# Transformer layer: dilated three-group attention, merge, output projection, convolved gated FFN

A Trainium2 kernel in Tile, and a series of changes to it. Each change is traced through the code, then its result is given.

The kernel normalizes `x` into a high part `hh` and a low part `hl`, so that projections run as three F32R matmuls. Forty-eight attention blocks (six units of eight) each project q, k and v from the `w` tiles of pool `pw` and apply a softmax with its maximum; units 0, 1, 3 and 4 keep partial results in DRAM tiles `ud`, which units 2 and 5 merge with their own into `od` (the last block's part stays in SBUF). Every step up to the feed-forward part is entered in `plan` with a time, and the list is emitted in order of time and then of entry; PE, Activation, DVE and Pool follow that order, while DMAs on `nc.sync`, the `x1` loads apart, are scheduled automatically. After the last block's `project`, `second_phase` closes `pw` and opens `pb` on the same side for the output projection and the `x1` residual rows. The feed-forward part then streams `w_up` and `w_down` through small rings.

## The inputs

The reference program's inputs, by name, type and shape:

~~~text
x: float32 [1, 1024, 1024]
mixer_norm: float32 [1, 1024]
ffn_norm: float32 [1, 1024]
attn_w_in: float32 [1, 1024, 4608]
attn_q_gain: float32 [1, 3, 64]
attn_k_gain: float32 [1, 3, 64]
attn_w_out: float32 [1, 512, 1024]
conv_w_in: float32 [0, 1024, 2048]
conv_b_in: float32 [0, 2048]
conv_dw_w: float32 [0, 31, 1024]
conv_dw_b: float32 [0, 1024]
conv_ln_g: float32 [0, 1024]
conv_ln_b: float32 [0, 1024]
conv_w_out: float32 [0, 1024, 1024]
conv_b_out: float32 [0, 1024]
hgrn_w_in: float32 [0, 1024, 4096]
hgrn_lb_logits: float32 [1, 1024]
hgrn_norm_g: float32 [0, 1024]
hgrn_w_out: float32 [0, 1024, 1024]
ffn_w_up: float32 [1, 1024, 5632]
ffn_conv_w: float32 [1, 3, 5632]
ffn_conv_b: float32 [1, 5632]
ffn_w_down: float32 [1, 2816, 1024]
~~~

## The kernel

This version passes the check below.

~~~python
from contextlib import ExitStack
import concourse.bass as bass
import concourse.tile as tile
from concourse import mybir
from concourse.masks import make_identity
from concourse._compat import with_exitstack
F32 = mybir.dt.float32
F32R = mybir.dt.float32r
I32 = mybir.dt.int32
AF = mybir.ActivationFunctionType
ALU = mybir.AluOpType
AX = mybir.AxisListType
PSUM = bass.MemoryType.PSUM
DRAM = bass.MemoryType.DRAM
P = 128
S = 1024
D = 1024
KT = D // P
NH = 8
DH = 64
GW = NH * DH
DIL = (1, 4, 16)
F = 2816
NF = F // P
EPS = 1e-6
NEG = -1e30
WA = 11
WB = 10
LA = 2
T0 = 4
T = [-.55, 1.1, 1.2, 2.7, 3.05, 5.05, 6.5, 7.5, 7.6, 8.5, 9.5, 8.6]
@with_exitstack
def trunk(ctx: ExitStack, tc: tile.TileContext, x, mixer_norm, ffn_norm, w_in, q_gain, k_gain,
          w_out, w_up, conv_w, conv_b, w_down, out):
    nc = tc.nc
    const = ctx.enter_context(tc.tile_pool(name="const", bufs=1))
    hh = const.tile([P, KT, S], F32R, name="hh")
    hl = const.tile([P, KT, S], F32R, name="hl")
    ident = const.tile([P, P], F32, name="ident")
    make_identity(nc, ident)
    gbc = const.tile([P, D], F32, name="gbc")
    half = const.tile([P, 8], F32, name="half")
    nc.gpsimd.memset(half, -0.5)
    mask = const.tile([P, 2, P], F32, name="mask")
    nc.gpsimd.memset(mask, 0.0)
    nc.gpsimd.affine_select(out=mask[:, 0], in_=mask[:, 0], compare_op=ALU.is_ge, fill=NEG, base=0,
                            pattern=[[1, P]], channel_multiplier=-1)
    nc.gpsimd.affine_select(out=mask[:, 1], in_=mask[:, 1], compare_op=ALU.is_ge, fill=NEG, base=0,
                            pattern=[[-1, P]], channel_multiplier=1)
    mask2 = const.tile([P, P], F32, name="mask2")
    par = const.tile([P, P], I32, name="par")
    nc.gpsimd.iota(par, pattern=[[1, P]], base=0, channel_multiplier=1)
    nc.vector.tensor_scalar(par, par, 1, None, op0=ALU.bitwise_and)
    nc.vector.tensor_scalar(mask2, par, NEG, None, op0=ALU.mult)
    nc.gpsimd.affine_select(out=mask2, in_=mask2, compare_op=ALU.is_ge, fill=NEG, base=0,
                            pattern=[[-1, P]], channel_multiplier=1)
    gains = const.tile([P, 6], F32, name="gains")
    cw = const.tile([P, 4, 2 * NF], F32, name="cw")
    grow = const.tile([6, P], F32, name="grow")
    dram = ctx.enter_context(tc.tile_pool(name="dram", bufs=1, space=DRAM))
    ud = {(g, hf): dram.tile([S, 264], F32, name=f"ud{g}{hf}") for g in range(3) for hf in range(2)}
    od = dram.tile([S, GW], F32, name="od")
    small = ctx.enter_context(tc.tile_pool(name="small", bufs=4))
    def rstd(ss, n, count):
        t = small.tile([P, 8], F32, name="ms")
        r = small.tile([P, 8], F32, name="rs")
        nc.gpsimd.tensor_scalar(t[:, :n], ss, 1.0 / count, EPS, op0=ALU.mult, op1=ALU.add)
        nc.gpsimd.tensor_tensor(r[:, :n], t[:, :n], half[:, :n], op=ALU.pow)
        return r[:, :n]
    pw = tc.tile_pool(name="pw", bufs=1, side="left", reuse_waits="tile")
    AW = pw.__enter__()
    pa = tc.tile_pool(name="pa", bufs=1, side="right", reuse_waits="tile")
    A = pa.__enter__()
    ppa = tc.tile_pool(name="ppa", bufs=1, space=PSUM, reuse_waits="tile")
    PA = ppa.__enter__()
    class Normed:
        def __init__(self, i, xt):
            self.i, self.xt = i, xt
            self.n = A.tile([P, D], F32, name="xn", tag="sm", bufs=2)
            ss = small.tile([P, 1], F32, name="ss1")
            nc.scalar.activation(self.n, xt, AF.Square, accum_out=ss)
            self.r = rstd(ss, 1, D)
        def scale(self):
            nc.vector.scalar_tensor_tensor(self.n, self.xt, self.r, gbc, op0=ALU.mult, op1=ALU.mult)
        def turn(self, q):
            pt = PA.tile([P, 4, P], F32, name="xT", tag="s", bufs=2)
            for j in range(4):
                kt = 4 * q + j
                nc.tensor.transpose(pt[:, j], self.n[:, kt * P:(kt + 1) * P], ident)
            dst = (slice(None), slice(4 * q, 4 * q + 4), slice(self.i * P, (self.i + 1) * P))
            nc.scalar.copy(hh[dst], pt)
            nc.vector.tensor_sub(hl[dst], pt, hh[dst].bitcast(F32))
    def toks(g, t, c):
        if g == 0:
            return t[..., c * P:(c + 1) * P]
        if g == 1:
            r, b = divmod(c, 2)
            return t[..., b * 512 + r:(b + 1) * 512:4]
        return t[..., c::8]
    def rows(g, t, c):
        if g == 0:
            return t[c * P:(c + 1) * P, :]
        if g == 1:
            r, b = divmod(c, 2)
            return t[b * 512:(b + 1) * 512, :].rearrange("(n r) c -> r n c", r=4)[r]
        return t.rearrange("(n r) c -> r n c", r=8)[c]
    units = [(0, 0), (1, 0), (2, 0), (1, 1), (2, 1), (0, 1)]
    last = {2: 0, 5: 1}
    Ws = {}
    def load_x(i):
        xt = A.tile([P, D], F32, name="xt", tag="wraw", bufs=4)
        nc.sync.dma_start(xt, x[i * P:(i + 1) * P, :])
        return xt
    def load_w(u, kt):
        g, hf = units[u]
        raw = AW.tile([P, 3, 256], F32, name="raw", bufs=3)
        src = w_in[kt * P:(kt + 1) * P, g * 3 * GW:(g + 1) * 3 * GW]
        nc.sync.dma_start(raw, src.rearrange("p (t c) -> p t c", t=3)[:, :, hf * 256:(hf + 1) * 256])
        w = AW.tile([P, 2, 768], F32R, name="w", bufs=WA)
        rv = raw.rearrange("p t c -> p (t c)")
        nc.scalar.copy(w[:, 0], rv)
        (nc.vector if kt % 2 else nc.gpsimd).tensor_sub(w[:, 1], rv, w[:, 0].bitcast(F32))
        Ws[u, kt] = w
    class Block:
        def __init__(self, u, n):
            self.u = u
            self.g, self.hf = units[u]
            self.c = n
            self.has_prev = n > 0 if self.g == 0 else self.g == 1 and n % 2 == 1
            self.prev = None
            self.pT = {}
        def project(self, k):
            if k == 0:
                self.qk = PA.tile([P, 512], F32, name="qk", bufs=2)
            if k == 2:
                self.vp = PA.tile([P, 256], F32, name="vp", bufs=1)
            if k < KT:
                a, b = toks(self.g, hh[:, k], self.c), toks(self.g, hl[:, k], self.c)
                w = Ws[self.u, k]
                nc.tensor.matmul(self.qk, a, w[:, 0, :512], start=k == 0, stop=False)
                nc.tensor.matmul(self.qk, a, w[:, 1, :512], start=False, stop=False)
                nc.tensor.matmul(self.qk, b, w[:, 0, :512], start=False, stop=k == KT - 1)
            k -= 2
            if k >= 0:
                a, b = toks(self.g, hh[:, k], self.c), toks(self.g, hl[:, k], self.c)
                w = Ws[self.u, k]
                nc.tensor.matmul(self.vp, a, w[:, 0, 512:], start=k == 0, stop=False)
                nc.tensor.matmul(self.vp, a, w[:, 1, 512:], start=False, stop=False)
                nc.tensor.matmul(self.vp, b, w[:, 0, 512:], start=False, stop=k == KT - 1)
        def norm(self):
            sq = A.tile([P, 512], F32, name="sq", bufs=1)
            nc.scalar.activation(sq, self.qk, AF.Square)
            ss = small.tile([P, 8], F32, name="ss8")
            nc.vector.tensor_reduce(ss, sq.rearrange("p (h d) -> p h d", d=DH), axis=AX.X, op=ALU.add)
            self.r = rstd(ss, 8, DH)
        def scale(self):
            self.qn = A.tile([P, 8, DH], F32, name="qn", bufs=2)
            nc.vector.tensor_tensor(self.qn, self.qk.rearrange("p (h d) -> p h d", d=DH),
                                    self.r[:, :, None].to_broadcast([P, 8, DH]), op=ALU.mult)
        def values(self):
            self.v = v = A.tile([P, 4, 2, DH], F32R, name="v", bufs=4)
            vv = self.vp.rearrange("p (h d) -> p h d", h=4)
            nc.scalar.copy(v[:, :, 0], vv)
            nc.vector.tensor_sub(v[:, :, 1], vv, v[:, :, 0].bitcast(F32))
        def kept(self):
            self.kT = kT = A.tile([P, 2, 2, 2 * P], F32R, name="kT", bufs=3)
            if self.has_prev:
                for z in range(2):
                    nc.gpsimd.tensor_copy(kT[:, z, :, :P], self.prev.kT[:, z, :, P:])
        def heads_T(self):
            g = self.g
            tr = PA.tile([P, 4, P], F32, name="tr", tag="tr", bufs=2)
            for j in range(4):
                nc.tensor.transpose(tr[:, j], self.qn[:, 2 * j:2 * j + 2], ident)
            self.qT = qT = A.tile([P, 2, 2, P], F32R, name="qT", bufs=2)
            kT = self.kT
            gq, gk = gains[:, g:g + 1], gains[:, 3 + g:4 + g]
            nc.scalar.activation(qT[:, 0], tr[:, 0:2], AF.Copy, scale=gq)
            nc.vector.scalar_tensor_tensor(qT[:, 1], tr[:, 0:2], gq, qT[:, 0].bitcast(F32),
                                           op0=ALU.mult, op1=ALU.subtract)
            kc = kT[:, :, :, P:]
            nc.scalar.activation(kc[:, 0], tr[:, 2:4], AF.Copy, scale=gk)
            nc.vector.scalar_tensor_tensor(kc[:, 1], tr[:, 2:4], gk, kc[:, 0].bitcast(F32),
                                           op0=ALU.mult, op1=ALU.subtract)
        def scores(self):
            g, hf, c = self.g, self.hf, self.c
            self.lo = lo = 0 if self.has_prev else P
            self.nk = 2 if self.has_prev else 1
            sc = [PA.tile([P, 2, 2 * P], F32, name=f"s{e}", tag="s", bufs=2) for e in range(2)]
            for p in range(2):
                for n, (zq, zk) in enumerate(((0, 0), (0, 1), (1, 0))):
                    for e in range(2):
                        hd = slice(e * DH, (e + 1) * DH)
                        nc.tensor.matmul(sc[e][:, p, lo:], self.qT[hd, zq, p], self.kT[hd, zk, p, lo:],
                                         start=n == 0, stop=n == 2)
            if self.u not in last:
                st = A.tile([P, 264], F32, name="ust", bufs=2)
            else:
                self.mt = A.tile([P, 3, 264], F32, name="mt", bufs=2)
                for z, gg in enumerate([gg for gg in range(3) if gg != g]):
                    nc.sync.dma_start(self.mt[:, z], rows(g, ud[gg, hf], c))
                st = self.mt[:, 2]
            self.st = st
            self.sm = sm = A.tile([P, 4, 2 * P], F32, name="sm", tag="sm", bufs=2)
            m = mask.rearrange("p a b -> p (a b)")[:, lo:] if g < 2 else mask2
            for h in range(4):
                p, e = divmod(h, 2)
                nc.vector.tensor_tensor_reduce(
                    out=sm[:, h, lo:], in0=sc[e][:, p, lo:], in1=m, op0=ALU.add, op1=ALU.min,
                    scale=-1.0, scalar=3e38, accum_out=st[:, 256 + h:257 + h])
                nc.scalar.activation(sm[:, h, lo:], sm[:, h, lo:], AF.Exp, scale=-1.0,
                                     bias=st[:, 256 + h:257 + h], accum_out=st[:, 260 + h:261 + h])
        def weights_T(self, p):
            lo, nk = self.lo, self.nk
            pt = PA.tile([P, 2, nk, P], F32, name="pt", tag="tr", bufs=2)
            for e in range(2):
                for j in range(nk):
                    nc.tensor.transpose(pt[:, e, j], self.sm[:, 2 * p + e, lo + j * P:lo + (j + 1) * P],
                                        ident)
            self.pT[p] = pT = A.tile([P, 2, 2, nk, P], F32R, name="pT", tag="pt", bufs=2)
            nc.scalar.copy(pT[:, 0], pt)
            nc.vector.tensor_sub(pT[:, 1], pt, pT[:, 0].bitcast(F32))
        def attend(self, p):
            g, hf, c = self.g, self.hf, self.c
            nk, pT, st = self.nk, self.pT[p], self.st
            vs = (self.prev.v, self.v) if self.has_prev else (self.v,)
            if p == 0:
                self.uo = PA.tile([P, 4, 2, DH], F32, name="u", bufs=1)
            uo = self.uo
            for e in range(2):
                h = 2 * p + e
                for j in range(nk):
                    nc.tensor.matmul(uo[:, h], pT[:, 0, e, j], vs[j][:, h],
                                     start=j == 0, stop=False)
                    nc.tensor.matmul(uo[:, h, 0], pT[:, 1, e, j], vs[j][:, h, 0],
                                     start=False, stop=j == nk - 1)
            if p == 0:
                return
            nc.vector.tensor_reduce(st[:, 0:256].rearrange("p (h d) -> p h d", h=4),
                                    uo.rearrange("p h z d -> p h d z"), axis=AX.X, op=ALU.add)
            if self.u in last:
                self.merge()
            else:
                nc.sync.dma_start(rows(g, ud[g, hf], c), st)
        def merge_weights(self):
            if self.u not in last:
                return
            mt = self.mt
            nm = small.tile([P, 4], F32, name="nm")
            neg, sums = mt[:, :, 256:260], mt[:, :, 260:264]
            nc.vector.tensor_reduce(nm, neg.rearrange("p g h -> p h g"), axis=AX.X, op=ALU.min)
            e = small.tile([P, 3, 4], F32, name="e")
            nc.vector.tensor_tensor(e, nm[:, None, :].to_broadcast([P, 3, 4]), neg, op=ALU.subtract)
            nc.scalar.activation(e, e, AF.Exp)
            z3 = small.tile([P, 3, 4], F32, name="z3")
            nc.gpsimd.tensor_tensor(z3, e, sums, op=ALU.mult)
            z = small.tile([P, 4], F32, name="z")
            nc.gpsimd.tensor_add(z, z3[:, 0], z3[:, 1])
            nc.gpsimd.tensor_add(z, z, z3[:, 2])
            self.e, self.z = e, z
        def merge_others(self):
            if self.u not in last:
                return
            mt = self.mt
            rz = small.tile([P, 4], F32, name="rz")
            nc.vector.reciprocal(rz, self.z)
            self.f = f = small.tile([P, 3, 4], F32, name="f")
            nc.gpsimd.tensor_tensor(f, self.e, rz[:, None, :].to_broadcast([P, 3, 4]), op=ALU.mult)
            self.o3 = o3 = A.tile([P, 2, 4, DH], F32, name="o3", bufs=1)
            for gg in range(2):
                nc.gpsimd.tensor_tensor(o3[:, gg], mt[:, gg, 0:256].rearrange("p (h d) -> p h d", h=4),
                                        f[:, gg, :, None].to_broadcast([P, 4, DH]), op=ALU.mult)
            nc.gpsimd.tensor_add(o3[:, 0], o3[:, 0], o3[:, 1])
        def merge(self):
            hf = self.hf
            o = A.tile([P, 4, DH], F32, name="o", bufs=2)
            nc.vector.tensor_tensor(o, self.st[:, 0:256].rearrange("p (h d) -> p h d", h=4),
                                    self.f[:, 2, :, None].to_broadcast([P, 4, DH]), op=ALU.mult)
            nc.gpsimd.tensor_add(o, o, self.o3[:, 0])
            self.o = o.rearrange("p h d -> p (h d)")
            if self is not blocks[-1]:
                nc.sync.dma_start(rows(self.g, od, self.c)[:, hf * 256:(hf + 1) * 256], self.o)
    plan = []
    def at(t, f, *args):
        plan.append((t, len(plan), f, args))
    xs = {}
    def get_x(i):
        xs[i] = load_x(i)
        if i == 0:
            nc.sync.dma_start(gbc, mixer_norm.to_broadcast([P, D]))
    def first(i):
        xs[i] = Normed(i, xs[i])
    def tp_gains():
        for t in range(2):
            nc.sync.dma_start(grow[0:3, t * DH:(t + 1) * DH], q_gain)
            nc.sync.dma_start(grow[3:6, t * DH:(t + 1) * DH], k_gain)
        tp = PA.tile([P, 512], F32, name="tp", tag="tr", bufs=2)
        nc.tensor.transpose(tp[:, :6], grow, ident[:6, :6])
        nc.vector.tensor_scalar(gains[:, 0:3], tp[:, 0:3], DH ** -0.5, None, op0=ALU.mult)
        nc.vector.tensor_copy(gains[:, 3:6], tp[:, 3:6])
    blocks = [Block(u, n) for u in range(6) for n in range(8)]
    for i in range(8):
        at(8 * i - 12 if i else -20, get_x, i)
        at(8 * i - 8.5 if i > 1 else -19 + 15.45 * i, first, i)
        at(8 * i - 5.5 if i else -18, lambda i: xs[i].scale(), i)
        at(8 * i - 3.5 if i else -17, lambda i: xs[i].turn(0), i)
        at(8 * i - 3.4 if i else -16.9, lambda i: xs[i].turn(1), i)
    at(2.5, tp_gains)
    SP = WA - KT
    for u in range(6):
        for kt in range(KT):
            if u == 0:
                at(-4 + kt * 0.1, load_w, u, kt)
            elif kt < SP:
                at(64 * u - 32 + 4 * kt, load_w, u, kt)
            else:
                at(64 * u - KT + (kt - SP) + 2 + .9, load_w, u, kt)
    for i, b in enumerate(blocks):
        b.prev = blocks[i - 1] if b.has_prev else None
        for k in range(KT + 2):
            at(8 * i + k, b.project, k)
        e = 8 * i + 8
        at(e + T[0], b.norm)
        at(e + T[1], b.values)
        at(e + T[2], b.kept)
        at(e + T[3], b.scale)
        at(e + T[4], b.heads_T)
        at(e + T[5], b.scores)
        at(e + T[6], b.weights_T, 0)
        at(e + T[7], b.weights_T, 1)
        at(e + T[8], b.merge_weights)
        at(e + T[9], b.attend, 0)
        at(e + T[10], b.attend, 1)
        at(e + T[11], b.merge_others)
    Bs = {}
    wo = {}
    N = 8 * len(blocks)
    def load_wo(kt):
        wo[kt] = A.tile([P, D], F32, name="wraw", tag="wraw", bufs=4)
        nc.sync.dma_start(wo[kt], w_out[kt * P:(kt + 1) * P, :])
    def second_phase():
        nonlocal pw
        pw.__exit__(None, None, None)
        pw = tc.tile_pool(name="pb", bufs=1, side="left", reuse_waits="tile")
        Bs["B"] = B = pw.__enter__()
        Bs["x1"] = [None] * 8
        nc.sync.dma_start(gbc, ffn_norm.to_broadcast([P, D]))
    def split_wo(kt):
        wo[kt] = split(wo[kt], nc.gpsimd if kt == 1 else nc.vector)
    def split(raw, eng):
        B = Bs["B"]
        h = B.tile(list(raw.shape), F32R, name="wh", tag="w", bufs=WB)
        l = B.tile(list(raw.shape), F32R, name="wl", tag="w", bufs=WB)
        nc.scalar.copy(h, raw)
        eng.tensor_sub(l, raw, h.bitcast(F32))
        return h, l
    def load_x1(i):
        Bs["x1"][i] = Bs["B"].tile([P, D], F32, name=f"x1_{i}", tag="x1", bufs=8)
        tc.keep_in_program_order(nc.sync.dma_start(Bs["x1"][i], x[i * P:(i + 1) * P, :]))
    ols, oTs, ys, n2 = {}, {}, {}, {}
    def load_o(i):
        ol = A.tile([P, GW], F32, name="ol", tag="qn", bufs=2)
        w = GW if i < 7 else 256
        nc.sync.dma_start(ol[:, :w], od[i * P:(i + 1) * P, :w])
        ols[i] = ol
    def turn_o(i):
        tr = PA.tile([P, 4, P], F32, name="otr", tag="tr", bufs=2)
        for j in range(4):
            src = blocks[-1].o[:, (j - 2) * P:(j - 1) * P] if i == 7 and j > 1 else ols[i][:, j * P:(j + 1) * P]
            nc.tensor.transpose(tr[:, j], src, ident)
        oTs[i] = oT = A.tile([P, 2, 4, P], F32R, name="oT", tag="wraw", bufs=4)
        nc.scalar.copy(oT[:, 0], tr)
        nc.vector.tensor_sub(oT[:, 1], tr, oT[:, 0].bitcast(F32))
    def out_project(i, hf):
        y = PA.tile([P, 512], F32, name="y", tag="qk", bufs=2)
        oT = oTs[i]
        cs = slice(hf * 512, (hf + 1) * 512)
        for kt in range(4):
            wh, wl = wo[kt]
            nc.tensor.matmul(y, oT[:, 0, kt], wh[:, cs], start=kt == 0, stop=False)
            nc.tensor.matmul(y, oT[:, 0, kt], wl[:, cs], start=False, stop=False)
            nc.tensor.matmul(y, oT[:, 1, kt], wh[:, cs], start=False, stop=kt == 3)
        x1 = Bs["x1"][i]
        nc.vector.tensor_add(x1[:, cs], x1[:, cs], y)
    at(N + 1.05, second_phase)
    for kt in range(4):
        at(N - 12, load_wo, kt)
        at(N + (1.2, 1.3, 3.2, 3.3)[kt], split_wo, kt)
    for i in range(8):
        t = N + T0 + 6 * i
        at(t - 8, load_o, i)
        at(t - 0.3, load_x1, i)
        at(t - 3.1 if i else t - 2.2, turn_o, i)
        at(t, out_project, i, 0)
        at(t + 3, out_project, i, 1)
        at(t + 3.1, lambda i: n2.update({i: Normed(i, Bs["x1"][i])}), i)
        at(t + 5.9, lambda i: n2[i].scale(), i)
        at(t + 9.2, lambda i: n2[i].turn(0), i)
        at(t + 9.3, lambda i: n2[i].turn(1), i)
    ET = mybir.EngineType
    ctx.enter_context(tc.manual_schedule(engines={ET.PE, ET.Activation, ET.DVE, ET.Pool}))
    for _, _, f, args in sorted(plan, key=lambda x: x[:2]):
        f(*args)
    ppa.__exit__(None, None, None)
    pa.__exit__(None, None, None)
    B, x1 = Bs["B"], Bs["x1"]
    pc = tc.tile_pool(name="pc", bufs=1, side="right", reuse_waits="tile")
    E = pc.__enter__()
    ppb = tc.tile_pool(name="ppb", bufs=1, space=PSUM, reuse_waits="tile")
    PB = ppb.__enter__()
    crow = E.tile([2 * NF, 4, P], F32, name="crow")
    nc.sync.dma_start(crow[:, 0:3], conv_w.rearrange("k (j p) -> j k p", p=P))
    nc.sync.dma_start(crow[:, 3], conv_b.rearrange("o (j p) -> (o j) p", p=P))
    C = 2
    NC = NF // C
    tasks = []
    for c in range(NC):
        a, b = c * C, c * C + 1
        if c < NC - 1:
            tasks += [("up", a)] + [("down", c - 1, i) for i in range(8) if c] + \
                [("up", NF + a), ("up", b), ("up", NF + b)]
        else:
            tasks += [("up", a), ("up", NF + a)] + [("down", c - 1, i) for i in range(4)] + \
                [("up", b), ("up", NF + b)] + [("down", c - 1, i) for i in range(4, 8)] + \
                [("down", c, i) for i in range(8)]
    need = []
    for t in tasks:
        if t[0] == "up":
            need.append(t)
        elif t[2] == 0:
            need += [("wd", t[1] * C), ("wd", t[1] * C + 1)]
    have = {}
    nxt = [0]
    def fetch(upto):
        while nxt[0] <= min(upto, len(need) - 1):
            k, j = need[nxt[0]]
            nxt[0] += 1
            if k == "up":
                src = w_up[:, j * P:(j + 1) * P].rearrange("(k p) f -> p k f", p=P)
                raw = E.tile([P, KT, P], F32, name="uraw", tag="raw", bufs=3)
            else:
                src = w_down[j * P:(j + 1) * P, :]
                raw = E.tile([P, D], F32, name="draw", tag="raw", bufs=3)
            nc.sync.dma_start(raw, src)
            have[k, j] = split(raw, nc.gpsimd)
    gates, G = {}, {}
    def up(ft):
        fetch(need.index(("up", ft)) + LA)
        wh, wl = have["up", ft]
        u = PB.tile([P, 2, 512], F32, name="u", tag="up", bufs=2)
        for t in range(2):
            for kt in range(KT):
                for n, (w, a) in enumerate(((wh, hh), (wh, hl), (wl, hh))):
                    nc.tensor.matmul(u[:, t], w[:, kt], a[:, kt, t * 512:(t + 1) * 512],
                                     start=kt == 0 and n == 0, stop=kt == KT - 1 and n == 2)
        u = u.rearrange("p a b -> p (a b)")
        c = E.tile([P, S], F32, name="c", tag="t", bufs=4)
        nc.scalar.activation(c, u, AF.Identity, scale=cw[:, 2, ft:ft + 1], bias=cw[:, 3, ft:ft + 1])
        for k in (1, 2):
            nc.vector.scalar_tensor_tensor(c[:, k:], u[:, :S - k], cw[:, 2 - k, ft:ft + 1], c[:, k:],
                                           op0=ALU.mult, op1=ALU.add)
        if ft < NF:
            nc.scalar.activation(c, c, AF.Silu)
            gates[ft] = c
            return
        j = ft - NF
        nc.vector.tensor_mul(c, gates[j], c)
        gh = E.tile([P, S], F32R, name="gh", tag="g", bufs=8)
        gl = E.tile([P, S], F32R, name="gl", tag="g", bufs=8)
        nc.scalar.copy(gh, c)
        nc.vector.tensor_sub(gl, c, gh.bitcast(F32))
        G[j] = gh, gl
    def down(c, i):
        if i == 0:
            fetch(need.index(("wd", c * C + 1)) + LA)
        ts = slice(i * P, (i + 1) * P)
        y = PB.tile([P, 2, 512], F32, name="y", tag="dn", bufs=2)
        for n in range(C):
            j = c * C + n
            (gh, gl), (wh, wl) = G[j], have["wd", j]
            for hf in range(2):
                cs = slice(hf * 512, (hf + 1) * 512)
                nc.tensor.matmul(y[:, hf], gh[:, ts], wh[:, cs], start=n == 0, stop=False)
                nc.tensor.matmul(y[:, hf], gh[:, ts], wl[:, cs], start=False, stop=False)
                nc.tensor.matmul(y[:, hf], gl[:, ts], wh[:, cs], start=False, stop=n == C - 1)
        nc.vector.tensor_add(x1[i], x1[i], y.rearrange("p a b -> p (a b)"))
        if c == NC - 1:
            nc.sync.dma_start(out[ts, :], x1[i])
    fetch(1)
    for k in range(4):
        cp = PB.tile([P, 512], F32, name="cp", tag="up", bufs=2)
        nc.tensor.transpose(cp[:, :2 * NF], crow[:, k], ident[:2 * NF, :2 * NF])
        nc.vector.tensor_copy(cw[:, k], cp[:, :2 * NF])
    for t in tasks:
        (up if t[0] == "up" else down)(*t[1:])
    ppb.__exit__(None, None, None)
    pc.__exit__(None, None, None)
    pw.__exit__(None, None, None)
_INS = ["x", "mixer_norm", "ffn_norm", "attn_w_in", "attn_q_gain", "attn_k_gain", "attn_w_out",
        "ffn_w_up", "ffn_conv_w", "ffn_conv_b", "ffn_w_down"]
_SQUEEZE = {"x", "attn_w_in", "attn_q_gain", "attn_k_gain", "attn_w_out", "ffn_w_up", "ffn_conv_w",
            "ffn_w_down"}
def kernel(**inputs):
    import numpy as np
    import concourse.bacc as bacc
    from concourse.bass_utils import run_bass_kernel_spmd
    nc = bacc.Bacc("TRN2", target_bir_lowering=False, num_devices=1, dynamic_dma_scratch_size=1024)
    arrays, args = {}, []
    for name in _INS:
        a = np.asarray(inputs[name])
        if name in _SQUEEZE:
            a = a.reshape(a.shape[1:])
        a = np.ascontiguousarray(a)
        arrays[f"in_{name}"] = a
        args.append(nc.dram_tensor(f"in_{name}", a.shape, mybir.dt.from_np(a.dtype),
                                   kind="ExternalInput").ap())
    o = nc.dram_tensor("out", (S, D), F32, kind="ExternalOutput").ap()
    with tile.TileContext(nc) as tc:
        trunk(tc, *args, o)
    r = run_bass_kernel_spmd(nc, [arrays], core_ids=[0])
    return r.results[0]["out"].reshape(1, S, D)
~~~

## The check

Each version is built for the chip and then run in the instruction-level simulator with its race detector on. The run must end, and the outputs must be finite and agree with the reference within bounds. A version can fail by a data race (a PSUM bank conflict among them), a semaphore race, a deadlock, NaN or inf, wrong values, a read of memory that it has not written, or a refusal by the build. The simulator fills memory that was never written with NaN and refuses most reads of bytes that still belong to an earlier tile. Tile gives a tile its slot at its first write; tiles of one tag take their slots in the order in which the code first writes them, while other ready work may be reordered; a deadlock over slots is found when the kernel is built.

## Change 1, to the kernel above

~~~diff
--- before.py
+++ after.py
@@ -24,8 +24,8 @@
 NF = F // P
 EPS = 1e-6
 NEG = -1e30
-WA = 11
-WB = 10
+WA = 12
+WB = 12
 LA = 2
 T0 = 4
 T = [-.55, 1.1, 1.2, 2.7, 3.05, 5.05, 6.5, 7.5, 7.6, 8.5, 9.5, 8.6]
@@ -108,7 +108,7 @@
     last = {2: 0, 5: 1}
     Ws = {}
     def load_x(i):
-        xt = A.tile([P, D], F32, name="xt", tag="wraw", bufs=4)
+        xt = A.tile([P, D], F32, name="xt", tag="wraw", bufs=2)
         nc.sync.dma_start(xt, x[i * P:(i + 1) * P, :])
         return xt
     def load_w(u, kt):
@@ -194,7 +194,7 @@
                         nc.tensor.matmul(sc[e][:, p, lo:], self.qT[hd, zq, p], self.kT[hd, zk, p, lo:],
                                          start=n == 0, stop=n == 2)
             if self.u not in last:
-                st = A.tile([P, 264], F32, name="ust", bufs=2)
+                st = A.tile([P, 264], F32, name="ust", bufs=3)
             else:
                 self.mt = A.tile([P, 3, 264], F32, name="mt", bufs=2)
                 for z, gg in enumerate([gg for gg in range(3) if gg != g]):
@@ -301,7 +301,7 @@
     blocks = [Block(u, n) for u in range(6) for n in range(8)]
     for i in range(8):
         at(8 * i - 12 if i else -20, get_x, i)
-        at(8 * i - 8.5 if i > 1 else -19 + 15.45 * i, first, i)
+        at(8 * i - 8.5 if i else -19, first, i)
         at(8 * i - 5.5 if i else -18, lambda i: xs[i].scale(), i)
         at(8 * i - 3.5 if i else -17, lambda i: xs[i].turn(0), i)
         at(8 * i - 3.4 if i else -16.9, lambda i: xs[i].turn(1), i)
@@ -336,7 +336,7 @@
     wo = {}
     N = 8 * len(blocks)
     def load_wo(kt):
-        wo[kt] = A.tile([P, D], F32, name="wraw", tag="wraw", bufs=4)
+        wo[kt] = A.tile([P, D], F32, name="wraw", tag="wraw", bufs=2)
         nc.sync.dma_start(wo[kt], w_out[kt * P:(kt + 1) * P, :])
     def second_phase():
         nonlocal pw
@@ -346,7 +346,9 @@
         Bs["x1"] = [None] * 8
         nc.sync.dma_start(gbc, ffn_norm.to_broadcast([P, D]))
     def split_wo(kt):
-        wo[kt] = split(wo[kt], nc.gpsimd if kt == 1 else nc.vector)
+        wo[kt] = split(wo[kt], nc.vector if kt % 2 else nc.gpsimd)
+        if kt < 2:
+            load_wo(kt + 2)
     def split(raw, eng):
         B = Bs["B"]
         h = B.tile(list(raw.shape), F32R, name="wh", tag="w", bufs=WB)
@@ -368,7 +370,7 @@
         for j in range(4):
             src = blocks[-1].o[:, (j - 2) * P:(j - 1) * P] if i == 7 and j > 1 else ols[i][:, j * P:(j + 1) * P]
             nc.tensor.transpose(tr[:, j], src, ident)
-        oTs[i] = oT = A.tile([P, 2, 4, P], F32R, name="oT", tag="wraw", bufs=4)
+        oTs[i] = oT = A.tile([P, 2, 4, P], F32R, name="oT", tag="pt", bufs=2)
         nc.scalar.copy(oT[:, 0], tr)
         nc.vector.tensor_sub(oT[:, 1], tr, oT[:, 0].bitcast(F32))
     def out_project(i, hf):
@@ -382,19 +384,20 @@
             nc.tensor.matmul(y, oT[:, 1, kt], wh[:, cs], start=False, stop=kt == 3)
         x1 = Bs["x1"][i]
         nc.vector.tensor_add(x1[:, cs], x1[:, cs], y)
+    at(N - 12, load_wo, 0)
+    at(N - 11.9, load_wo, 1)
     at(N + 1.05, second_phase)
     for kt in range(4):
-        at(N - 12, load_wo, kt)
-        at(N + (1.2, 1.3, 3.2, 3.3)[kt], split_wo, kt)
+        at(N + 1.2 + 0.7 * kt, split_wo, kt)
     for i in range(8):
         t = N + T0 + 6 * i
-        at(t - 8, load_o, i)
+        at(t - 6.5, load_o, i)
         at(t - 0.3, load_x1, i)
-        at(t - 3.1 if i else t - 2.2, turn_o, i)
+        at(t - 1.2, turn_o, i)
         at(t, out_project, i, 0)
         at(t + 3, out_project, i, 1)
         at(t + 3.1, lambda i: n2.update({i: Normed(i, Bs["x1"][i])}), i)
-        at(t + 5.9, lambda i: n2[i].scale(), i)
+        at(t + 6.4, lambda i: n2[i].scale(), i)
         at(t + 9.2, lambda i: n2[i].turn(0), i)
         at(t + 9.3, lambda i: n2[i].turn(1), i)
     ET = mybir.EngineType
~~~

The change resizes several buffer rings, halves the `wraw` ring, moves `oT` into the two-slot `pt` ring, and has `split_wo` issue the later `w_out` loads, with some steps retimed. Two things are to be checked: whether each `wraw` slot has had its last read issued before `load_x` or `load_wo` refills it, and whether `oT` and the last blocks' `pT` tiles can alternate in `pt` without a cyclic wait.

`xt` and `wo` now share two `wraw` slots. `load_x(i + 2)` runs at 8i+4, and the last reader of tile i, `scale`, at 8i-5.5 (-18 for i = 0). `load_wo` 0 and 1 run at 372 and 372.1, after tile 7's `scale` at 50.5. `load_wo` 2 and 3 stand in `split_wo` behind `split`, whose `nc.scalar.copy(h, raw)` and `eng.tensor_sub` are the reads of the slot to be refilled. Each refill waits for reads issued earlier.

In `pt`, with N = 384, the first writes come in this order: block 46's `pT` at 382.5 and 383.5, `oT` 0 at 386.8, block 47's `pT` at 390.5 and 391.5, `oT` 1 at 392.8, `oT` 2 at 398.8. From `oT` 0 on, the slot each one takes was last read at 384.5, 385.5, 391 (`out_project(0, 1)`), 392.5 and 393.5. From `oT` 3 on, the reader is `out_project(i - 2, 1)`, 7.8 earlier.

Every such read precedes the write in code, and the four compute engines follow code order, so each wait points backwards and no cycle closes.

Verdict: it passes the check.

Result: the version passed the check.

## Change 2, on top of change 1

~~~diff
--- before.py
+++ after.py
@@ -108,7 +108,7 @@
     last = {2: 0, 5: 1}
     Ws = {}
     def load_x(i):
-        xt = A.tile([P, D], F32, name="xt", tag="wraw", bufs=2)
+        xt = A.tile([P, D], F32, name="xt", tag="pt", bufs=2)
         nc.sync.dma_start(xt, x[i * P:(i + 1) * P, :])
         return xt
     def load_w(u, kt):
@@ -286,8 +286,6 @@
     xs = {}
     def get_x(i):
         xs[i] = load_x(i)
-        if i == 0:
-            nc.sync.dma_start(gbc, mixer_norm.to_broadcast([P, D]))
     def first(i):
         xs[i] = Normed(i, xs[i])
     def tp_gains():
~~~

The change moves the `xt` input tiles from the `wraw` ring to the two-slot `pt` ring that `pT` and `oT` use, and removes the `mixer_norm` load from `get_x`. Two things are to be checked: whether `gbc` is written before `Normed.scale` first reads it, and whether `xt` and `pT` tiles can take turns in `pt` without a cyclic wait between engines.

`gbc` is `const.tile([P, D], F32, name="gbc")`. The diff removes `nc.sync.dma_start(gbc, mixer_norm.to_broadcast([P, D]))` from `get_x`. The write that remains is `nc.sync.dma_start(gbc, ffn_norm.to_broadcast([P, D]))` in `second_phase`, at N + 1.05 = 385.05. The first reader is `scale` of input tile 0 at -18: `nc.vector.scalar_tensor_tensor(self.n, self.xt, self.r, gbc, ...)` reads all 1024 columns. In code order the read stands before the write, so the later DMA waits for the read and the read waits for no write. DVE reads bytes of `gbc` that are still unwritten; on a chip, `hh` and `hl` would be built from leftover bytes.

The second place holds. At 15.5 block 0's second `pT` finds `xt` 3 in one slot until `scale` at 18.5 and the first `pT` in the other until `attend(0)` at 16.5. It takes the slot that frees first. PE reaches `attend(0)` with operands written by 14.5, without the stalled Activation copy, so the build completes and execution stops at `gbc`.

Verdict: it reads memory that it has not written, or goes out of bounds.

Result: the version read memory that it had not written, or went out of bounds.

~~~text
RuntimeError: Attempt to read data for sbuf tensor gbc_65 (id: 9) accessed memory that's uninitialized
~~~

## Change 3, on top of change 1

~~~diff
--- before.py
+++ after.py
@@ -67,6 +67,7 @@
         nc.gpsimd.tensor_scalar(t[:, :n], ss, 1.0 / count, EPS, op0=ALU.mult, op1=ALU.add)
         nc.gpsimd.tensor_tensor(r[:, :n], t[:, :n], half[:, :n], op=ALU.pow)
         return r[:, :n]
+    nc.sync.dma_start(gbc, mixer_norm.to_broadcast([P, D]))
     pw = tc.tile_pool(name="pw", bufs=1, side="left", reuse_waits="tile")
     AW = pw.__enter__()
     pa = tc.tile_pool(name="pa", bufs=1, side="right", reuse_waits="tile")
@@ -90,6 +91,9 @@
             dst = (slice(None), slice(4 * q, 4 * q + 4), slice(self.i * P, (self.i + 1) * P))
             nc.scalar.copy(hh[dst], pt)
             nc.vector.tensor_sub(hl[dst], pt, hh[dst].bitcast(F32))
+    for t in range(2):
+        nc.sync.dma_start(grow[0:3, t * DH:(t + 1) * DH], q_gain)
+        nc.sync.dma_start(grow[3:6, t * DH:(t + 1) * DH], k_gain)
     def toks(g, t, c):
         if g == 0:
             return t[..., c * P:(c + 1) * P]
@@ -108,7 +112,7 @@
     last = {2: 0, 5: 1}
     Ws = {}
     def load_x(i):
-        xt = A.tile([P, D], F32, name="xt", tag="wraw", bufs=2)
+        xt = A.tile([P, D], F32, name="xt", tag="pt", bufs=2)
         nc.sync.dma_start(xt, x[i * P:(i + 1) * P, :])
         return xt
     def load_w(u, kt):
@@ -286,26 +290,21 @@
     xs = {}
     def get_x(i):
         xs[i] = load_x(i)
-        if i == 0:
-            nc.sync.dma_start(gbc, mixer_norm.to_broadcast([P, D]))
     def first(i):
         xs[i] = Normed(i, xs[i])
     def tp_gains():
-        for t in range(2):
-            nc.sync.dma_start(grow[0:3, t * DH:(t + 1) * DH], q_gain)
-            nc.sync.dma_start(grow[3:6, t * DH:(t + 1) * DH], k_gain)
         tp = PA.tile([P, 512], F32, name="tp", tag="tr", bufs=2)
         nc.tensor.transpose(tp[:, :6], grow, ident[:6, :6])
         nc.vector.tensor_scalar(gains[:, 0:3], tp[:, 0:3], DH ** -0.5, None, op0=ALU.mult)
         nc.vector.tensor_copy(gains[:, 3:6], tp[:, 3:6])
     blocks = [Block(u, n) for u in range(6) for n in range(8)]
     for i in range(8):
-        at(8 * i - 12 if i else -20, get_x, i)
-        at(8 * i - 8.5 if i else -19, first, i)
-        at(8 * i - 5.5 if i else -18, lambda i: xs[i].scale(), i)
-        at(8 * i - 3.5 if i else -17, lambda i: xs[i].turn(0), i)
-        at(8 * i - 3.4 if i else -16.9, lambda i: xs[i].turn(1), i)
-    at(2.5, tp_gains)
+        at(8 * i - 9, get_x, i)
+        at(8 * i - 8.5, first, i)
+        at(8 * i - 3.6, lambda i: xs[i].scale(), i)
+        at(8 * i - 3.5, lambda i: xs[i].turn(0), i)
+        at(8 * i - 3.4, lambda i: xs[i].turn(1), i)
+    at(-1, tp_gains)
     SP = WA - KT
     for u in range(6):
         for kt in range(KT):
@@ -335,30 +334,28 @@
     Bs = {}
     wo = {}
     N = 8 * len(blocks)
-    def load_wo(kt):
-        wo[kt] = A.tile([P, D], F32, name="wraw", tag="wraw", bufs=2)
-        nc.sync.dma_start(wo[kt], w_out[kt * P:(kt + 1) * P, :])
     def second_phase():
         nonlocal pw
         pw.__exit__(None, None, None)
         pw = tc.tile_pool(name="pb", bufs=1, side="left", reuse_waits="tile")
         Bs["B"] = B = pw.__enter__()
-        Bs["x1"] = [None] * 8
         nc.sync.dma_start(gbc, ffn_norm.to_broadcast([P, D]))
-    def split_wo(kt):
-        wo[kt] = split(wo[kt], nc.vector if kt % 2 else nc.gpsimd)
-        if kt < 2:
-            load_wo(kt + 2)
-    def split(raw, eng):
+        for kt in range(4):
+            wo[kt] = split(w_out[kt * P:(kt + 1) * P, :], [P, D])
+        Bs["x1"] = [B.tile([P, D], F32, name=f"x1_{i}", tag="x1", bufs=8) for i in range(8)]
+        for i in range(8):
+            nc.sync.dma_start(Bs["x1"][i], x[i * P:(i + 1) * P, :])
+    nsplit = [0]
+    def split(src, shape):
         B = Bs["B"]
-        h = B.tile(list(raw.shape), F32R, name="wh", tag="w", bufs=WB)
-        l = B.tile(list(raw.shape), F32R, name="wl", tag="w", bufs=WB)
+        raw = B.tile(shape, F32, name="wraw", bufs=2)
+        nc.sync.dma_start(raw, src)
+        h = B.tile(shape, F32R, name="wh", tag="w", bufs=WB)
+        l = B.tile(shape, F32R, name="wl", tag="w", bufs=WB)
         nc.scalar.copy(h, raw)
-        eng.tensor_sub(l, raw, h.bitcast(F32))
+        nsplit[0] += 1
+        (nc.vector if nsplit[0] in (2, 4) else nc.gpsimd).tensor_sub(l, raw, h.bitcast(F32))
         return h, l
-    def load_x1(i):
-        Bs["x1"][i] = Bs["B"].tile([P, D], F32, name=f"x1_{i}", tag="x1", bufs=8)
-        tc.keep_in_program_order(nc.sync.dma_start(Bs["x1"][i], x[i * P:(i + 1) * P, :]))
     ols, oTs, ys, n2 = {}, {}, {}, {}
     def load_o(i):
         ol = A.tile([P, GW], F32, name="ol", tag="qn", bufs=2)
@@ -384,22 +381,17 @@
             nc.tensor.matmul(y, oT[:, 1, kt], wh[:, cs], start=False, stop=kt == 3)
         x1 = Bs["x1"][i]
         nc.vector.tensor_add(x1[:, cs], x1[:, cs], y)
-    at(N - 12, load_wo, 0)
-    at(N - 11.9, load_wo, 1)
-    at(N + 1.05, second_phase)
-    for kt in range(4):
-        at(N + 1.2 + 0.7 * kt, split_wo, kt)
+    at(N + T0 - 8, second_phase)
     for i in range(8):
         t = N + T0 + 6 * i
         at(t - 6.5, load_o, i)
-        at(t - 0.3, load_x1, i)
         at(t - 1.2, turn_o, i)
         at(t, out_project, i, 0)
         at(t + 3, out_project, i, 1)
         at(t + 3.1, lambda i: n2.update({i: Normed(i, Bs["x1"][i])}), i)
         at(t + 6.4, lambda i: n2[i].scale(), i)
-        at(t + 9.2, lambda i: n2[i].turn(0), i)
-        at(t + 9.3, lambda i: n2[i].turn(1), i)
+        at(t + 8.5, lambda i: n2[i].turn(0), i)
+        at(t + 8.6, lambda i: n2[i].turn(1), i)
     ET = mybir.EngineType
     ctx.enter_context(tc.manual_schedule(engines={ET.PE, ET.Activation, ET.DVE, ET.Pool}))
     for _, _, f, args in sorted(plan, key=lambda x: x[:2]):
@@ -439,13 +431,9 @@
             k, j = need[nxt[0]]
             nxt[0] += 1
             if k == "up":
-                src = w_up[:, j * P:(j + 1) * P].rearrange("(k p) f -> p k f", p=P)
-                raw = E.tile([P, KT, P], F32, name="uraw", tag="raw", bufs=3)
+                have[k, j] = split(w_up[:, j * P:(j + 1) * P].rearrange("(k p) f -> p k f", p=P), [P, KT, P])
             else:
-                src = w_down[j * P:(j + 1) * P, :]
-                raw = E.tile([P, D], F32, name="draw", tag="raw", bufs=3)
-            nc.sync.dma_start(raw, src)
-            have[k, j] = split(raw, nc.gpsimd)
+                have[k, j] = split(w_down[j * P:(j + 1) * P, :], [P, D])
     gates, G = {}, {}
     def up(ft):
         fetch(need.index(("up", ft)) + LA)
~~~

The change hoists the gain loads, moves `xt` into `pt` with new times, and makes `second_phase` run at `N + T0 - 8`, issuing all `w_out` splits and `x1` loads from `pb`. Two things are to be checked: whether the `pt` ring's waits resolve with `xt` between two `pT` tiles, and whether the `w` tiles of `pw` stay valid until the last block's `project` has read them.

In `pt`, `get_x(3)` at 15 falls between block 0's `pT` tiles at 14.5 and 15.5. `xt` 3 takes the slot of `xt` 2, last read by `scale` at 12.4. The second `pT` waits for the first, whose reader `attend(0)` stands at 16.5. PE gets there with operands written by 14.5, so the wait ends; blocks 1 to 4 repeat this.

`second_phase` now runs at N + T0 - 8 = 380, after `project(4)` of block 47. `project(7)` to `project(9)`, at 383 to 385, still read `Ws[5, 5]` to `Ws[5, 7]`. `pb` opens on the same side, and its 90112 bytes per partition cover the 82944 of `pw`. The `wh` and `wl` writes land in the space of `pw`, so each must wait for PE's reads of the `w` tiles on its own bytes.

Before `project(7)`, PE has block 46's `weights_T(0)` at 382.5, and the Trainium skill's TensorE page says matmuls start in program order. Those transposes read `sm`, written by the Exp of `scores` at 381.05. Activation's Exp stands behind the `split` copies, and the DVE reduction feeding it behind the `split` subtractions. Both engines wait for PE and PE for them: deadlock.

Verdict: it deadlocks.

Result: the version deadlocked.

~~~text
DeadlockException: Deadlock detected!
  line 509, in kernel: with tile.TileContext(nc) as tc:
~~~

## Change 4, on top of change 1

~~~diff
--- before.py
+++ after.py
@@ -67,6 +67,7 @@
         nc.gpsimd.tensor_scalar(t[:, :n], ss, 1.0 / count, EPS, op0=ALU.mult, op1=ALU.add)
         nc.gpsimd.tensor_tensor(r[:, :n], t[:, :n], half[:, :n], op=ALU.pow)
         return r[:, :n]
+    nc.sync.dma_start(gbc, mixer_norm.to_broadcast([P, D]))
     pw = tc.tile_pool(name="pw", bufs=1, side="left", reuse_waits="tile")
     AW = pw.__enter__()
     pa = tc.tile_pool(name="pa", bufs=1, side="right", reuse_waits="tile")
@@ -90,6 +91,9 @@
             dst = (slice(None), slice(4 * q, 4 * q + 4), slice(self.i * P, (self.i + 1) * P))
             nc.scalar.copy(hh[dst], pt)
             nc.vector.tensor_sub(hl[dst], pt, hh[dst].bitcast(F32))
+    for t in range(2):
+        nc.sync.dma_start(grow[0:3, t * DH:(t + 1) * DH], q_gain)
+        nc.sync.dma_start(grow[3:6, t * DH:(t + 1) * DH], k_gain)
     def toks(g, t, c):
         if g == 0:
             return t[..., c * P:(c + 1) * P]
@@ -108,7 +112,7 @@
     last = {2: 0, 5: 1}
     Ws = {}
     def load_x(i):
-        xt = A.tile([P, D], F32, name="xt", tag="wraw", bufs=2)
+        xt = A.tile([P, D], F32, name="xt", tag="pt", bufs=2)
         nc.sync.dma_start(xt, x[i * P:(i + 1) * P, :])
         return xt
     def load_w(u, kt):
@@ -286,26 +290,21 @@
     xs = {}
     def get_x(i):
         xs[i] = load_x(i)
-        if i == 0:
-            nc.sync.dma_start(gbc, mixer_norm.to_broadcast([P, D]))
     def first(i):
         xs[i] = Normed(i, xs[i])
     def tp_gains():
-        for t in range(2):
-            nc.sync.dma_start(grow[0:3, t * DH:(t + 1) * DH], q_gain)
-            nc.sync.dma_start(grow[3:6, t * DH:(t + 1) * DH], k_gain)
         tp = PA.tile([P, 512], F32, name="tp", tag="tr", bufs=2)
         nc.tensor.transpose(tp[:, :6], grow, ident[:6, :6])
         nc.vector.tensor_scalar(gains[:, 0:3], tp[:, 0:3], DH ** -0.5, None, op0=ALU.mult)
         nc.vector.tensor_copy(gains[:, 3:6], tp[:, 3:6])
     blocks = [Block(u, n) for u in range(6) for n in range(8)]
     for i in range(8):
-        at(8 * i - 12 if i else -20, get_x, i)
-        at(8 * i - 8.5 if i else -19, first, i)
-        at(8 * i - 5.5 if i else -18, lambda i: xs[i].scale(), i)
-        at(8 * i - 3.5 if i else -17, lambda i: xs[i].turn(0), i)
-        at(8 * i - 3.4 if i else -16.9, lambda i: xs[i].turn(1), i)
-    at(2.5, tp_gains)
+        at(8 * i - 9, get_x, i)
+        at(8 * i - 8.5, first, i)
+        at(8 * i - 3.6, lambda i: xs[i].scale(), i)
+        at(8 * i - 3.5, lambda i: xs[i].turn(0), i)
+        at(8 * i - 3.4, lambda i: xs[i].turn(1), i)
+    at(-1, tp_gains)
     SP = WA - KT
     for u in range(6):
         for kt in range(KT):
@@ -336,7 +335,7 @@
     wo = {}
     N = 8 * len(blocks)
     def load_wo(kt):
-        wo[kt] = A.tile([P, D], F32, name="wraw", tag="wraw", bufs=2)
+        wo[kt] = A.tile([P, D], F32, name="wraw", bufs=2)
         nc.sync.dma_start(wo[kt], w_out[kt * P:(kt + 1) * P, :])
     def second_phase():
         nonlocal pw
@@ -358,7 +357,7 @@
         return h, l
     def load_x1(i):
         Bs["x1"][i] = Bs["B"].tile([P, D], F32, name=f"x1_{i}", tag="x1", bufs=8)
-        tc.keep_in_program_order(nc.sync.dma_start(Bs["x1"][i], x[i * P:(i + 1) * P, :]))
+        nc.sync.dma_start(Bs["x1"][i], x[i * P:(i + 1) * P, :])
     ols, oTs, ys, n2 = {}, {}, {}, {}
     def load_o(i):
         ol = A.tile([P, GW], F32, name="ol", tag="qn", bufs=2)
@@ -398,10 +397,10 @@
         at(t + 3, out_project, i, 1)
         at(t + 3.1, lambda i: n2.update({i: Normed(i, Bs["x1"][i])}), i)
         at(t + 6.4, lambda i: n2[i].scale(), i)
-        at(t + 9.2, lambda i: n2[i].turn(0), i)
-        at(t + 9.3, lambda i: n2[i].turn(1), i)
+        at(t + 8.5, lambda i: n2[i].turn(0), i)
+        at(t + 8.6, lambda i: n2[i].turn(1), i)
     ET = mybir.EngineType
-    ctx.enter_context(tc.manual_schedule(engines={ET.PE, ET.Activation, ET.DVE, ET.Pool}))
+    ctx.enter_context(tc.manual_schedule(engines={ET.PE, ET.Activation, ET.DVE, ET.Pool, ET.SP}))
     for _, _, f, args in sorted(plan, key=lambda x: x[:2]):
         f(*args)
     ppa.__exit__(None, None, None)
~~~

The change hoists the gain loads, puts `xt` in the `pt` ring with new times, gives `wo` its own `wraw` tag, and adds `ET.SP` to the manual schedule. Two things are to be checked: whether every wait of a DMA on `nc.sync` can be met with that queue in code order, and whether a `pT` tile's wait for its `pt` slot ends when an `xt` comes between two `pT` tiles.

With `ET.SP` listed, DMAs issue in code order, so each needs its slot and data from earlier code. An `xt` at 8i-9 takes a slot last read by `scale` at 8(i-2)-3.6 for i = 2, by `scale` of tile 2 at 12.4 for i = 3 (issued at 15), and from i = 4 by `scale` of tile i - 1 or by a block's `attend(1)`, 2.6 and 5.5 earlier. `raw` and `wraw` refills follow the copy and subtraction of the old tile. Block 40's `mt` loads at 333.05 follow block 39's `ud` store at 329.5. `load_o(7)` at 423.5 follows the last merge at 393.5. `x1` loads begin at 387.7, after `pw`'s last reader at 385. Every DMA waits on earlier code.

In `pt`, `xt` 3 at 15 stands between block 0's `pT` tiles at 14.5 and 15.5. The second `pT` needs the first one's slot, last read by `attend(0)` at 16.5. Until then PE has `project` steps at 16, which use `hh` columns turned by 12.6 and resident weights. PE needs nothing behind Activation's waiting copy, so it runs `attend(0)` and the slot comes free. Blocks 1 to 4 have the same spacing.

Verdict: it passes the check.

Result: the version passed the check.

## Change 5, on top of change 4

~~~diff
--- before.py
+++ after.py
@@ -132,7 +132,6 @@
             self.c = n
             self.has_prev = n > 0 if self.g == 0 else self.g == 1 and n % 2 == 1
             self.prev = None
-            self.pT = {}
         def project(self, k):
             if k == 0:
                 self.qk = PA.tile([P, 512], F32, name="qk", bufs=2)
@@ -221,12 +220,12 @@
                 for j in range(nk):
                     nc.tensor.transpose(pt[:, e, j], self.sm[:, 2 * p + e, lo + j * P:lo + (j + 1) * P],
                                         ident)
-            self.pT[p] = pT = A.tile([P, 2, 2, nk, P], F32R, name="pT", tag="pt", bufs=2)
+            self.pT = pT = A.tile([P, 2, 2, nk, P], F32R, name="pT", tag="pt", bufs=2)
             nc.scalar.copy(pT[:, 0], pt)
             nc.vector.tensor_sub(pT[:, 1], pt, pT[:, 0].bitcast(F32))
         def attend(self, p):
             g, hf, c = self.g, self.hf, self.c
-            nk, pT, st = self.nk, self.pT[p], self.st
+            nk, pT, st = self.nk, self.pT, self.st
             vs = (self.prev.v, self.v) if self.has_prev else (self.v,)
             if p == 0:
                 self.uo = PA.tile([P, 4, 2, DH], F32, name="u", bufs=1)
@@ -334,36 +333,33 @@
     Bs = {}
     wo = {}
     N = 8 * len(blocks)
-    def load_wo(kt):
-        wo[kt] = A.tile([P, D], F32, name="wraw", bufs=2)
-        nc.sync.dma_start(wo[kt], w_out[kt * P:(kt + 1) * P, :])
     def second_phase():
         nonlocal pw
         pw.__exit__(None, None, None)
         pw = tc.tile_pool(name="pb", bufs=1, side="left", reuse_waits="tile")
         Bs["B"] = B = pw.__enter__()
-        Bs["x1"] = [None] * 8
         nc.sync.dma_start(gbc, ffn_norm.to_broadcast([P, D]))
-    def split_wo(kt):
-        wo[kt] = split(wo[kt], nc.vector if kt % 2 else nc.gpsimd)
-        if kt < 2:
-            load_wo(kt + 2)
-    def split(raw, eng):
+        for kt in range(4):
+            wo[kt] = split(w_out[kt * P:(kt + 1) * P, :], [P, D])
+        Bs["x1"] = [B.tile([P, D], F32, name=f"x1_{i}", tag="x1", bufs=8) for i in range(8)]
+    nsplit = [0]
+    def split(src, shape):
         B = Bs["B"]
-        h = B.tile(list(raw.shape), F32R, name="wh", tag="w", bufs=WB)
-        l = B.tile(list(raw.shape), F32R, name="wl", tag="w", bufs=WB)
+        raw = B.tile(shape, F32, name="wraw", bufs=2)
+        nc.sync.dma_start(raw, src)
+        h = B.tile(shape, F32R, name="wh", tag="w", bufs=WB)
+        l = B.tile(shape, F32R, name="wl", tag="w", bufs=WB)
         nc.scalar.copy(h, raw)
-        eng.tensor_sub(l, raw, h.bitcast(F32))
+        nsplit[0] += 1
+        (nc.vector if nsplit[0] in (2, 4) else nc.gpsimd).tensor_sub(l, raw, h.bitcast(F32))
         return h, l
-    def load_x1(i):
-        Bs["x1"][i] = Bs["B"].tile([P, D], F32, name=f"x1_{i}", tag="x1", bufs=8)
-        nc.sync.dma_start(Bs["x1"][i], x[i * P:(i + 1) * P, :])
     ols, oTs, ys, n2 = {}, {}, {}, {}
     def load_o(i):
         ol = A.tile([P, GW], F32, name="ol", tag="qn", bufs=2)
         w = GW if i < 7 else 256
         nc.sync.dma_start(ol[:, :w], od[i * P:(i + 1) * P, :w])
         ols[i] = ol
+        nc.sync.dma_start(Bs["x1"][i], x[i * P:(i + 1) * P, :])
     def turn_o(i):
         tr = PA.tile([P, 4, P], F32, name="otr", tag="tr", bufs=2)
         for j in range(4):
@@ -383,15 +379,10 @@
             nc.tensor.matmul(y, oT[:, 1, kt], wh[:, cs], start=False, stop=kt == 3)
         x1 = Bs["x1"][i]
         nc.vector.tensor_add(x1[:, cs], x1[:, cs], y)
-    at(N - 12, load_wo, 0)
-    at(N - 11.9, load_wo, 1)
-    at(N + 1.05, second_phase)
-    for kt in range(4):
-        at(N + 1.2 + 0.7 * kt, split_wo, kt)
+    at(N + T0 - 8, second_phase)
     for i in range(8):
         t = N + T0 + 6 * i
         at(t - 6.5, load_o, i)
-        at(t - 0.3, load_x1, i)
         at(t - 1.2, turn_o, i)
         at(t, out_project, i, 0)
         at(t + 3, out_project, i, 1)
@@ -400,7 +391,7 @@
         at(t + 8.5, lambda i: n2[i].turn(0), i)
         at(t + 8.6, lambda i: n2[i].turn(1), i)
     ET = mybir.EngineType
-    ctx.enter_context(tc.manual_schedule(engines={ET.PE, ET.Activation, ET.DVE, ET.Pool, ET.SP}))
+    ctx.enter_context(tc.manual_schedule(engines={ET.PE, ET.Activation, ET.DVE, ET.Pool}))
     for _, _, f, args in sorted(plan, key=lambda x: x[:2]):
         f(*args)
     ppa.__exit__(None, None, None)
@@ -438,13 +429,9 @@
             k, j = need[nxt[0]]
             nxt[0] += 1
             if k == "up":
-                src = w_up[:, j * P:(j + 1) * P].rearrange("(k p) f -> p k f", p=P)
-                raw = E.tile([P, KT, P], F32, name="uraw", tag="raw", bufs=3)
+                have[k, j] = split(w_up[:, j * P:(j + 1) * P].rearrange("(k p) f -> p k f", p=P), [P, KT, P])
             else:
-                src = w_down[j * P:(j + 1) * P, :]
-                raw = E.tile([P, D], F32, name="draw", tag="raw", bufs=3)
-            nc.sync.dma_start(raw, src)
-            have[k, j] = split(raw, nc.gpsimd)
+                have[k, j] = split(w_down[j * P:(j + 1) * P, :], [P, D])
     gates, G = {}, {}
     def up(ft):
         fetch(need.index(("up", ft)) + LA)
~~~

The change keeps one `self.pT` per block, loads raw weights inside `split` from `pb`, moves `second_phase` to `N + T0 - 8`, and returns SP to automatic scheduling. Two things are to be checked: whether the `w` tiles of `pw` stay valid until the last block's `project` has read them, and whether `self.pT` names the tile of head pair `p` when `attend(p)` is called.

`second_phase` runs at N + T0 - 8 = 380. Block 47 calls `project(k)` at 376 + k, so `project(5)` to `project(9)` come afterwards, and `project(7)` to `project(9)` read `Ws[5, 5]` to `Ws[5, 7]`. `second_phase` exits `pw` and opens `pb` on the same `side="left"`: 2 + 12 + 8 slots of 4096 bytes, 90112 in all, over `pw`'s 3 × 3072 + 12 × 6144 = 82944. The `wh` and `wl` writes of `split` land in the space of `pw`, and each waits until PE has done its reads of the `w` tiles on its own bytes, at the latest in `project(9)` at 385.

PE follows code order and first meets block 46's `weights_T(0)` at 382.5, which transposes `sm`. `sm` comes from `scores` at 381.05: a DVE `tensor_tensor_reduce`, then an Activation Exp. Both stand behind the `split` instructions issued at 380 on those engines. `split` waits for PE, PE waits for Exp, and Exp waits behind `split`: a closed circle.

The second place is also broken: at `attend(0)` (e + 8.5), `self.pT` already names the tile that `weights_T(1)` made at e + 7.5. That would spoil values, but only in execution; the circle over slots stops the build first.

Verdict: it deadlocks.

Result: the version deadlocked.

~~~text
DeadlockException: Deadlock detected!
  line 507, in kernel: with tile.TileContext(nc) as tc:
~~~

## Change 6, on top of change 4

~~~diff
--- before.py
+++ after.py
@@ -132,7 +132,6 @@
             self.c = n
             self.has_prev = n > 0 if self.g == 0 else self.g == 1 and n % 2 == 1
             self.prev = None
-            self.pT = {}
         def project(self, k):
             if k == 0:
                 self.qk = PA.tile([P, 512], F32, name="qk", bufs=2)
@@ -221,12 +220,12 @@
                 for j in range(nk):
                     nc.tensor.transpose(pt[:, e, j], self.sm[:, 2 * p + e, lo + j * P:lo + (j + 1) * P],
                                         ident)
-            self.pT[p] = pT = A.tile([P, 2, 2, nk, P], F32R, name="pT", tag="pt", bufs=2)
+            self.pT = pT = A.tile([P, 2, 2, nk, P], F32R, name="pT", tag="pt", bufs=2)
             nc.scalar.copy(pT[:, 0], pt)
             nc.vector.tensor_sub(pT[:, 1], pt, pT[:, 0].bitcast(F32))
         def attend(self, p):
             g, hf, c = self.g, self.hf, self.c
-            nk, pT, st = self.nk, self.pT[p], self.st
+            nk, pT, st = self.nk, self.pT, self.st
             vs = (self.prev.v, self.v) if self.has_prev else (self.v,)
             if p == 0:
                 self.uo = PA.tile([P, 4, 2, DH], F32, name="u", bufs=1)
@@ -334,30 +333,28 @@
     Bs = {}
     wo = {}
     N = 8 * len(blocks)
-    def load_wo(kt):
-        wo[kt] = A.tile([P, D], F32, name="wraw", bufs=2)
-        nc.sync.dma_start(wo[kt], w_out[kt * P:(kt + 1) * P, :])
     def second_phase():
         nonlocal pw
         pw.__exit__(None, None, None)
         pw = tc.tile_pool(name="pb", bufs=1, side="left", reuse_waits="tile")
         Bs["B"] = B = pw.__enter__()
-        Bs["x1"] = [None] * 8
         nc.sync.dma_start(gbc, ffn_norm.to_broadcast([P, D]))
-    def split_wo(kt):
-        wo[kt] = split(wo[kt], nc.vector if kt % 2 else nc.gpsimd)
-        if kt < 2:
-            load_wo(kt + 2)
-    def split(raw, eng):
+        for kt in range(4):
+            wo[kt] = split(w_out[kt * P:(kt + 1) * P, :], [P, D])
+        Bs["x1"] = [B.tile([P, D], F32, name=f"x1_{i}", tag="x1", bufs=8) for i in range(8)]
+        for i in range(8):
+            nc.sync.dma_start(Bs["x1"][i], x[i * P:(i + 1) * P, :])
+    nsplit = [0]
+    def split(src, shape):
         B = Bs["B"]
-        h = B.tile(list(raw.shape), F32R, name="wh", tag="w", bufs=WB)
-        l = B.tile(list(raw.shape), F32R, name="wl", tag="w", bufs=WB)
+        raw = B.tile(shape, F32, name="wraw", bufs=2)
+        nc.sync.dma_start(raw, src)
+        h = B.tile(shape, F32R, name="wh", tag="w", bufs=WB)
+        l = B.tile(shape, F32R, name="wl", tag="w", bufs=WB)
         nc.scalar.copy(h, raw)
-        eng.tensor_sub(l, raw, h.bitcast(F32))
+        nsplit[0] += 1
+        (nc.vector if nsplit[0] in (2, 4) else nc.gpsimd).tensor_sub(l, raw, h.bitcast(F32))
         return h, l
-    def load_x1(i):
-        Bs["x1"][i] = Bs["B"].tile([P, D], F32, name=f"x1_{i}", tag="x1", bufs=8)
-        nc.sync.dma_start(Bs["x1"][i], x[i * P:(i + 1) * P, :])
     ols, oTs, ys, n2 = {}, {}, {}, {}
     def load_o(i):
         ol = A.tile([P, GW], F32, name="ol", tag="qn", bufs=2)
@@ -383,15 +380,10 @@
             nc.tensor.matmul(y, oT[:, 1, kt], wh[:, cs], start=False, stop=kt == 3)
         x1 = Bs["x1"][i]
         nc.vector.tensor_add(x1[:, cs], x1[:, cs], y)
-    at(N - 12, load_wo, 0)
-    at(N - 11.9, load_wo, 1)
     at(N + 1.05, second_phase)
-    for kt in range(4):
-        at(N + 1.2 + 0.7 * kt, split_wo, kt)
     for i in range(8):
         t = N + T0 + 6 * i
         at(t - 6.5, load_o, i)
-        at(t - 0.3, load_x1, i)
         at(t - 1.2, turn_o, i)
         at(t, out_project, i, 0)
         at(t + 3, out_project, i, 1)
@@ -400,7 +392,7 @@
         at(t + 8.5, lambda i: n2[i].turn(0), i)
         at(t + 8.6, lambda i: n2[i].turn(1), i)
     ET = mybir.EngineType
-    ctx.enter_context(tc.manual_schedule(engines={ET.PE, ET.Activation, ET.DVE, ET.Pool, ET.SP}))
+    ctx.enter_context(tc.manual_schedule(engines={ET.PE, ET.Activation, ET.DVE, ET.Pool}))
     for _, _, f, args in sorted(plan, key=lambda x: x[:2]):
         f(*args)
     ppa.__exit__(None, None, None)
@@ -438,13 +430,9 @@
             k, j = need[nxt[0]]
             nxt[0] += 1
             if k == "up":
-                src = w_up[:, j * P:(j + 1) * P].rearrange("(k p) f -> p k f", p=P)
-                raw = E.tile([P, KT, P], F32, name="uraw", tag="raw", bufs=3)
+                have[k, j] = split(w_up[:, j * P:(j + 1) * P].rearrange("(k p) f -> p k f", p=P), [P, KT, P])
             else:
-                src = w_down[j * P:(j + 1) * P, :]
-                raw = E.tile([P, D], F32, name="draw", tag="raw", bufs=3)
-            nc.sync.dma_start(raw, src)
-            have[k, j] = split(raw, nc.gpsimd)
+                have[k, j] = split(w_down[j * P:(j + 1) * P, :], [P, D])
     gates, G = {}, {}
     def up(ft):
         fetch(need.index(("up", ft)) + LA)
~~~

The change keeps one `self.pT` per block, moves raw weight loads into `split` with a two-slot `wraw` in `pb`, issues all `x1` loads in `second_phase`, and returns SP to automatic scheduling. Two things are to be checked: whether each `attend(p)` reads through `self.pT` the tile that `weights_T(p)` made, and whether each `wraw` slot is free of readers before `split` loads it again.

For each block, `weights_T(0)` runs at e + 6.5 and `weights_T(1)` at e + 7.5. Both assign `self.pT`, so after e + 7.5 it names the tile of head pair 1. `attend(0)` runs at e + 8.5 and `attend(1)` at e + 9.5, and each takes `self.pT` when it is called. In `attend(0)`, h is 0 and 1, yet `pT[:, 0, e, j]` holds the transposed weights of heads 2 and 3.

So `uo[:, 0]` becomes head 2's weights times head 0's `v`, and `uo[:, 1]` head 3's weights times head 1's `v`. The sums in `st[:, 260:262]` and the negated maxima in `st[:, 256:258]` are still those of heads 0 and 1. Half the heads of all 48 blocks are wrong. Every read is of written, finite bytes that its tile still owns, so the fault shows in the output values.

The `wraw` place holds. `split` reads `raw` by `nc.scalar.copy(h, raw)` and one `tensor_sub`; a later load into the same slot comes after both in code and waits for them.

Verdict: it gives wrong values.

Result: the version gave wrong values.

~~~text
output 0 (1, 1024, 1024): relative error 1.104e+00 (under 2e-2 is asked for); farthest at (0, 925, 833): 35.90217971801758 for -34.80363464355469
~~~
